# A change to a kernel

A Trainium2 kernel in Tile for eight cores. Each change is traced through the code before it is run; then its result is given, and at the end why.

## The inputs

From the reference program:

~~~python
D_MODEL = 1024
BATCH = 1
SEQ = 256
DEPTH = 1
MEM_LEN = 256
MOBA_HEADS = D_MODEL // 128
MOBA_HEAD_DIM = 64
MOBA_WIDTH = MOBA_HEADS * MOBA_HEAD_DIM
MOBA_BLOCK = 256
MOBA_TOPK = 3
MOBA_Q_CHUNK = 32
GLA_HEADS = 4
GLA_VAL_DIM = (D_MODEL // 2) // GLA_HEADS
GLA_KEY_DIM = GLA_VAL_DIM // 2
GLA_K_WIDTH = GLA_HEADS * GLA_KEY_DIM
GLA_V_WIDTH = GLA_HEADS * GLA_VAL_DIM
GLA_GATE_RANK = 16
GLA_GATE_TEMP = 16.0
GLA_CHUNK = 64
MIX_WIDTH = MOBA_WIDTH + GLA_V_WIDTH
IN_SPLITS = (MOBA_WIDTH, MOBA_WIDTH, MOBA_WIDTH, GLA_K_WIDTH, GLA_K_WIDTH, GLA_V_WIDTH, GLA_V_WIDTH, GLA_GATE_RANK)
IN_WIDTH = 3 * MOBA_WIDTH + 2 * GLA_K_WIDTH + 2 * GLA_V_WIDTH + GLA_GATE_RANK
XATTN_HEADS = 4
XATTN_HEAD_DIM = D_MODEL // XATTN_HEADS
D_FF = 4 * D_MODEL
LN_EPS = 1e-5
RMS_EPS = 1e-6
DEEPNORM_ALPHA = (2.0 * DEPTH) ** 0.25
DEEPNORM_BETA = (8.0 * DEPTH) ** -0.25
kernel_name = "hymba_moba_gla_deepnorm_layer"
_drawn_inputs = setup_float32
def setup_float32(seed: int = 0) -> dict:
    key = jax.random.key(0)
    ks = jax.random.split(key, 32)
    f32 = jnp.float32
    def nrm(k, shape, fan_in, gain=1.0):
        return jax.random.normal(k, shape, f32) * (gain * fan_in ** -0.5)
    L = DEPTH
    b = DEEPNORM_BETA
    in_gains = (1.0, 1.0, b, 1.0, 1.0, b, 1.0, 1.0)
    pieces = [nrm(ks[10 + i], (L, D_MODEL, w), D_MODEL, g) for i, (w, g) in enumerate(zip(IN_SPLITS, in_gains))]
    w_in = jnp.concatenate(pieces, axis=-1)
    xkv = jnp.concatenate([nrm(ks[20], (L, D_MODEL, D_MODEL), D_MODEL), nrm(ks[21], (L, D_MODEL, D_MODEL), D_MODEL, b)], axis=-1)
    return {
        "x": jax.random.normal(ks[0], (BATCH, SEQ, D_MODEL), f32),
        "mem": jax.random.normal(ks[1], (BATCH, MEM_LEN, D_MODEL), f32),
        "w_in": w_in,
        "w_gate_up": nrm(ks[2], (L, GLA_GATE_RANK, GLA_K_WIDTH), GLA_GATE_RANK),
        "b_gate": 0.1 * jax.random.normal(ks[3], (L, GLA_K_WIDTH), f32),
        "gla_norm_g": 1.0 + 0.02 * jax.random.normal(ks[4], (L, GLA_VAL_DIM), f32),
        "w_mix_o": nrm(ks[5], (L, MIX_WIDTH, D_MODEL), MIX_WIDTH, b),
        "ln1_g": 1.0 + 0.02 * jax.random.normal(ks[6], (L, D_MODEL), f32),
        "ln1_b": 0.02 * jax.random.normal(ks[7], (L, D_MODEL), f32),
        "w_xq": nrm(ks[8], (L, D_MODEL, D_MODEL), D_MODEL),
        "w_xkv": xkv,
        "w_xo": nrm(ks[9], (L, D_MODEL, D_MODEL), D_MODEL, b),
        "ln2_g": 1.0 + 0.02 * jax.random.normal(ks[22], (L, D_MODEL), f32),
        "ln2_b": 0.02 * jax.random.normal(ks[23], (L, D_MODEL), f32),
        "w_ff1": nrm(ks[24], (L, D_MODEL, D_FF), D_MODEL, b),
        "w_ff2": nrm(ks[25], (L, D_FF, D_MODEL), D_FF, b),
        "ln3_g": 1.0 + 0.02 * jax.random.normal(ks[26], (L, D_MODEL), f32),
        "ln3_b": 0.02 * jax.random.normal(ks[27], (L, D_MODEL), f32),
    }
def setup_float32(seed=0):
    import zlib
    import numpy as np
    out = dict(_drawn_inputs(seed))
    spreads = {}
    factors = {'w_gate_up': 2.839,
     'b_gate': 7.089,
     'gla_norm_g': 25.296,
     'ln1_g': 2.716,
     'ln1_b': 2.861,
     'ln2_g': 7.664,
     'ln2_b': 7.863,
     'ln3_g': 7.821,
     'ln3_b': 8.73}
    for name, (base, spread) in spreads.items():
        noise = np.random.default_rng([zlib.crc32(name.encode()), seed]).standard_normal(out[name].shape)
        drawn = base * np.exp(spread * noise) if base else spread * noise
        out[name] = __import__('jax').numpy.asarray(drawn.astype(out[name].dtype))
    for name, factor in factors.items():
        out[name] = (out[name] * factor).astype(out[name].dtype)
    return out
def setup_inputs():
    return {k: jnp.asarray(v).astype(jnp.bfloat16) for k, v in setup_float32(0).items()}
~~~

## The kernel

This version passes the check below. Parts that the changes do not touch are left out, as marked.

~~~python
import ml_dtypes
import numpy as np
import concourse.bass as bass
import concourse.tile as tile
from concourse import mybir
BF = mybir.dt.bfloat16
F32 = mybir.dt.float32
AF = mybir.ActivationFunctionType
OP = mybir.AluOpType
AX = mybir.AxisListType
ET = mybir.EngineType
CORES = ("core_a", "core_b", "hbm")
PAIRS = ("core_a", "core_b")
ALPHA = 2.0 ** 0.25
LN_EPS = 1e-5
RMS_EPS = 1e-6
def input_shard_spec():
    return {
        "w_gate_up": (None, None, PAIRS),
        "b_gate": (None, PAIRS),
        "w_mix_o": (None, None, CORES),
        "w_xq": (None, None, PAIRS),
        "w_xo": (None, PAIRS, None),
        "w_ff1": (None, None, CORES),
        "w_ff2": (None, CORES, None),
    }
def _consts():
    bf = ml_dtypes.bfloat16
    p = np.arange(128)
    c = np.zeros((128, 260), np.float32)
    c[:, 0:128] = np.eye(128)
    c[:, 128:192] = 1.0 / 128
    c[:, 192] = 1.0 / 1024
    c[:, 195] = 1.0 / 1024
    c[:, 196:260] = np.arange(64)[None, :] >= (p % 64)[:, None]
    d = np.zeros((128, 1408), np.float32)
    for g in range(4):
        for q in range(4):
            for r4 in range(4):
                d[4 * g + r4 : 128 : 16, 32 * (4 * g + q) + 2 * (4 * r4 + q)] = 1
    for r in range(16):
        for k in range(8):
            d[16 * k + r, 512 + 128 * (k % 2) + 2 * (4 * r + k // 2)] = 1
    for r in range(16):
        d[r, 768 + 8 * r : 776 + 8 * r] = 1
    for i in range(2):
        for q in range(4):
            d[4 * i + q, 896 + 128 * i + 2 * q : 1024 + 128 * i : 8] = 1
    f = np.zeros((128, 130), np.float32)
    for r in range(8):
        f[2 * r, 0] = 1
        f[2 * r + 1, 1] = 1
        d[2 * r, 1152:1280] = 1
        d[2 * r + 1, 1280:1408] = 1
    f[:, 2:130] = (p[:, None] // 8 == p[None, :] // 8) / 4.0
    al = np.zeros((8, 128, 384), np.float32)
    for h in range(8):
        slope = 2.0 ** (-8.0 * (h + 1) / 8)
        for ti, (off, n) in enumerate(((0, 128), (128, 256))):
            e = (ti * 128 + p)[:, None] - np.arange(n)[None, :]
            al[h, :, off : off + n] = np.where(e >= 0, -slope * e, -1e30)
    return c.astype(bf), d.astype(bf), f, al.astype(bf)
def kernel(tc, ins, outs):
    nc = tc.nc
    G = [list(range(8))]
    pid = nc.partition_id()
    hh = pid // 2
    half = pid % 2
    cb, cd, cf, cal = _consts()
    tcb, tcd = nc.inline_tensor(cb, name="cbf"), nc.inline_tensor(cd, name="cbf2")
    tcf, tal = nc.inline_tensor(cf, name="cf32"), nc.inline_tensor(cal, name="calibi")
    V, A, P, T, SY = nc.vector, nc.scalar, nc.gpsimd, nc.tensor, nc.sync
    L, H = slice(0, 64), slice(64, 128)
# ... lines 74 to 77 left out
    ):
        def S(name, shape, dt=BF):
            return sb.tile(shape, dt, name=name, tag=name)
        def ps(name):
            return pp.tile([128, 512], F32, name=name, tag="ps")
        def psb(name):
            return pp.tile([128, 1024], BF, name=name, tag="ps")
        def mm(out, lhsT, rhs, start=True, stop=True):
            T.matmul(out, lhsT, rhs, start=start, stop=stop)
# ... lines 87 to 94 left out
        outall = [S("outall%d" % a, [128, 8, 256]) for a in range(2)]
        FILL = S("FILL", [128, 1])
        V.memset(FILL[:], 0.0)
        C = S("C", [128, 260])
        X = S("X", [128, 2, 1024])
        WI = S("WI", [128, 8, 576])
        I = S("I", [128, 128])
        P.memset(I[:], 1.0)
        P.affine_select(I[:], I[:], [[-1, 128]], OP.is_equal, 0.0, base=0, channel_multiplier=1)
        I = I[:]
        ASD = S("ASD", [128, 2, 128])
        ASL = S("ASL", [128, 128])
        P.memset(ASD[:], 0.0)
        CE = S("CE", [128, 4], F32)
# ... lines 109 to 112 left out
        EPS, REPS, LOGEPS, SIXTY = (CE[:, i : i + 1] for i in range(4))
        fb = pf.tile([128, 512], F32, name="fb", tag="fb")
        def fill(n):
            for _ in range(n):
                mm(fb[:], FILL[:].to_broadcast([128, 128]), FILL[:].to_broadcast([128, 512]))
        def after(d, earlier):
            tc.add_manual_dep(
                d.ins,
                earlier.ins.name,
                mybir.DependencyInfo(mybir.DependencyClass.Sync, mybir.DependencyReason.DATA),
                reason="keep the rings free for the exchange",
            )
# ... lines 125 to 128 left out
        ):
            sems = list(cc.sems)
            def bcast(out, in_, **kw):
                s = sems.pop(0)
                inc = cc.remote_dma_broadcast_einops(out, in_, remote_sem=s, **kw)
                trig = cc.last_trigger
                cc.wait_inc(s, inc, acquire=[out])
                return trig
            x = ins["x"][:][0].rearrange("(t p) c -> p t c", p=128)
            w_in = ins["w_in"][:][0].rearrange("(k p) f -> p k f", p=128)
            SY.dma_start(out=X[:, 0, :], in_=x[:, 0, :])
            A.dma_start(out=X[:, 1, :], in_=x[:, 1, :])
            def wi(dst, n, src, eng=SY):
                eng.dma_start(out=WI[:, :, dst : dst + n], in_=w_in[:, :, bass.ds(src, n)])
            wi(256, 16, 3072, A)
            A.preload_act_table_set("natural_log_exp_and_others")
            wi(64, 64, 1536 + hh * 64)
            wi(0, 64, pid * 64)
            WG = S("WG", [16, 64])
            SY.dma_start(out=WG[:], in_=ins["w_gate_up"][:][0])
            BG = S("BG", [128, 1])
            SY.dma_start(out=BG[H, :], in_=ins["b_gate"][:].rearrange("o f -> f o"))
            wi(192, 64, 1792 + hh * 64)
            wi(128, 64, 512 + pid * 64)
            SY.dma_start(out=C[:, 128:260], in_=tcb[:, 128:260])
            wi(320, 64, 2560 + pid * 64)
            AL = S("AL", [128, 384])
            SY.dma_start(out=AL[:], in_=tal[bass.ds(pid, 1)].rearrange("o p f -> (o p) f"))
            wi(448, 64, 2048 + (pid + 1 - 2 * half) * 64)
            wi(512, 64, 2048 + pid * 64)
            wi(384, 64, 1024 + pid * 64)
            GN = S("GN", [128, 1])
            SY.dma_start(out=GN[H, :], in_=ins["gla_norm_g"][:][:, bass.ds(half * 64, 64)].rearrange("o f -> f o"))
            MEM = S("MEM", [128, 2, 1024])
            SY.dma_start(out=MEM[:], in_=ins["mem"][:][0].rearrange("(t p) c -> p t c", p=128))
            VR = S("VR", [32, 128])
            for i, n in enumerate(("ln1_g", "ln1_b", "ln2_g", "ln2_b")):
                SY.dma_start(out=VR[8 * i : 8 * i + 8], in_=ins[n][:].rearrange("o (k f) -> (o k) f", k=8))
            WM = S("WM", [128, 8, 128])
            wm = ins["w_mix_o"][:][0]
            SY.dma_start(out=WM[L], in_=wm[0:512].rearrange("(k p) f -> p k f", p=64))
            SY.dma_start(out=WM[H], in_=wm[512:1024].rearrange("(k p) f -> p k f", p=64))
            xkv = ins["w_xkv"][:][0].rearrange("(k p) f -> p k f", p=128)
            wq = ins["w_xq"][:][0].rearrange("(k p) f -> p k f", p=128)
            WQ = S("WQ", [128, 8, 256])
            WK = S("WK", [128, 8, 256])
            WV = S("WV", [128, 8, 256])
            SY.dma_start(out=WK[:], in_=xkv[:, :, bass.ds(hh * 256, 256)])
            SY.dma_start(out=WQ[:, 0:4], in_=wq[:, 0:4])
            F = S("F", [16, 2], F32)
            FB = S("FB", [16, 256])
            E0, E1 = C[:, 192:194], C[:, 194:196]
            TRI = C[:, 196:260].bitcast(mybir.dt.uint16)
            SEL2, SELM, SELE, SEL2B = F[:, 0:2], FB[:, 0:128], FB[:, 128:256], FB[:, 0:256:128]
            def flip(dst, src, r, g, copy):
                t = psb("flip")
                for i in range(4):
                    k = 4 * g + i
                    T.transpose(t[:, i * 128 : i * 128 + 128], src[:, r, k * 128 : k * 128 + 128], I)
                return lambda: copy(
                    dst[:, 4 * g : 4 * g + 4, r * 128 : r * 128 + 128], t[:, 0:512].rearrange("p (k r) -> p k r", k=4)
                )
            fill(5)
            XT = S("XT", [128, 8, 256])
            for r in range(2):
                for g in range(2):
                    flip(XT, X, r, g, A.copy if g > r else V.tensor_copy)()
            gp = ps("gp")
            for k in range(8):
                mm(gp[0:16, 0:256], WI[:, k, 256:272], XT[:, k, :], start=k == 0, stop=k == 7)
            BGF = S("BGF", [128, 1], F32)
            V.tensor_copy(BGF[H], BG[H])
            GLR = S("GLR", [16, 256])
            A.copy(GLR[:], gp[0:16, 0:256])
            zp = ps("zp")
            mm(zp[H, 0:256], WG[:], GLR[:])
            ZA = S("ZA", [128, 256], F32)
            ZM = S("ZM", [128, 256], F32)
            A.activation(ZA[H], zp[H, 0:256], AF.Abs, bias=BGF[H])
            V.tensor_scalar(ZM[H], zp[H, 0:256], BGF[H], 0.0, OP.add, OP.min)
            ZE = S("ZE", [128, 256], F32)
            A.activation(ZE[H], ZA[H], AF.Exp, scale=-1.0)
            ZL = S("ZL", [128, 256], F32)
            A.activation(ZL[H], ZE[H], AF.Ln, bias=1.0)
            B = S("B", [128, 256], F32)
            V.tensor_tensor_scan(B[H], ZM[H], ZL[H], 0.0, OP.add, OP.subtract)
            def proj(name, lo):
                t = ps(name)
                for k in range(8):
                    mm(t[:, 0:256], WI[:, k, lo : lo + 128], XT[:, k, :], start=k == 0, stop=k == 7)
                return t
            ap_ = proj("ap", 0)
            bp_ = proj("bp", 128)
            rp = ps("rp")
            def gate(ks):
                for k in ks:
                    mm(rp[H, 0:256], WI[:, k, 320:384], XT[:, k, :], start=k == 0, stop=k == 7)
            gate(range(4))
            QK = S("QK", [64, 2, 256])
            A.mul(QK[:, 0], ap_[L, 0:256], 0.125)
            A.copy(QK[:, 1], bp_[L, 0:256])
            sp = ps("sp")
            mm(sp[:, 0:128], I, AL[:, 0:128], stop=False)
            mm(sp[:, 128:384], I, AL[:, 128:384], start=False, stop=False)
            mm(sp[:, 0:128], QK[:, 0, 0:128], QK[:, 1, 0:128], start=False, stop=False)
            mm(sp[:, 128:384], QK[:, 0, 128:256], QK[:, 1, :], start=False)
            gate(range(4, 8))
            D = S("D", [128, 256], F32)
            D2 = S("D2", [128, 4, 128], F32)
            ch = lambda a: a.rearrange("p (c t) -> p c t", c=4)
            pr = lambda a: a.rearrange("p (i t) -> p i t", i=2)
            up = lambda a: a.rearrange("p (i u t) -> p i u t", i=2, u=2)
            ref = up(B[H])[:, :, 0, 63:64].to_broadcast([64, 2, 64])
            V.tensor_tensor(ch(D[H]), ch(B[H]), ch(B[H])[:, :, 31:32].to_broadcast([64, 4, 64]), OP.subtract)
            P.tensor_tensor(pr(D2[H, 0]), up(B[H])[:, :, 1], ref, OP.subtract)
            P.tensor_tensor(pr(D2[H, 1]), ref, up(B[H])[:, :, 0], OP.subtract)
            V.tensor_scalar(D[H], D[H], 1280.0, -1280.0, OP.min, OP.max)
            V.tensor_scalar(D2[H, 2], B[H, 128:256], B[H, 127:128], None, OP.subtract)
            V.tensor_scalar(D2[H, 3], B[H, 0:128], B[H, 127:128], -1.0, OP.subtract, OP.mult)
            EX = S("EX", [128, 2, 256], F32)
            E2 = S("E2", [128, 4, 128], F32)
            A.activation(EX[H, 0], D[H], AF.Exp, scale=1.0 / 16)
            A.activation(EX[H, 1], D[H], AF.Exp, scale=-1.0 / 16)
            A.activation(E2[H], D2[H], AF.Exp, scale=1.0 / 16)
            NM = [S("NM%d" % i, [128, 1], F32) for i in range(2)]
            SM = [S("SM%d" % i, [128, 1], F32) for i in range(2)]
            RS = [S("RS%d" % i, [128, 1], F32) for i in range(2)]
            PE_ = [S("PE_%d" % i, [128, 128 + 128 * i]) for i in range(2)]
            PN = S("PN", [128, 384])
            parts = ((0, 128), (128, 256))
            VV = S("VV", [128, 2, 128])
            VA = S("VA", [128, 2, 64])
            for i, (o, n) in enumerate(parts):
                V.tensor_reduce(NM[i][:], sp[:, o : o + n], AX.X, OP.max, negate=True)
            def weights(i):
                o, n = parts[i]
                A.activation(PE_[i][:], sp[:, o : o + n], AF.Exp, bias=NM[i][:], accum_out=SM[i][:])
            def normed(i):
                o, n = parts[i]
                V.reciprocal(RS[i][:], SM[i][:])
                V.tensor_scalar(PN[:, o : o + n], PE_[i][:], RS[i][:], 1.0 / ALPHA, OP.mult, OP.mult)
            GNF = S("GNF", [128, 1], F32)
            RC = S("RC", [128, 256], F32)
            SG = S("SG", [128, 256], F32)
            A.activation(RC[H], rp[H, 0:256], AF.Relu, bias=SIXTY[H])
            weights(0)
            A.activation(RC[H], RC[H], AF.Exp, scale=-1.0, bias=SIXTY[H])
            QD = S("QD", [128, 2, 256])
            V.scalar_tensor_tensor(QD[H, 0], ap_[H, 0:256], 0.125, EX[H, 0], OP.mult, OP.mult)
            V.tensor_tensor(QD[H, 1], bp_[H, 0:256], EX[H, 1], OP.mult)
            Q2 = S("Q2", [128, 4, 128])
            V.scalar_tensor_tensor(pr(Q2[H, 0]), up(ap_[H, 0:256])[:, :, 1], 0.125, pr(E2[H, 0]), OP.mult, OP.mult)
            V.tensor_tensor(pr(Q2[H, 1]), up(bp_[H, 0:256])[:, :, 0], pr(E2[H, 1]), OP.mult)
            V.scalar_tensor_tensor(Q2[H, 2], ap_[H, 128:256], 0.125, E2[H, 2], OP.mult, OP.mult)
            V.tensor_tensor(Q2[H, 3], bp_[H, 0:128], E2[H, 3], OP.mult)
            vg = ps("vg")
            def vgla(r):
                for k in range(8):
                    mm(vg[:, r * 128 : r * 128 + 128], XT[:, k, r * 128 : r * 128 + 128], WI[:, k, 448:576], start=k == 0, stop=k == 7)
            va = {}
            def vmoba(r):
                if r == 0:
                    va[0] = ps("va")
                for k in range(8):
                    mm(va[0][:, r * 64 : r * 64 + 64], XT[:, k, r * 128 : r * 128 + 128], WI[:, k, 384:448], start=k == 0, stop=k == 7)
            vgla(0)
            ad, al = ps("ad"), ps("al")
            for b in range(2):
                for u in range(2):
                    c = slice(128 * b + 64 * u, 128 * b + 64 * u + 64)
                    mm(ad[64 * u : 64 * u + 64, 64 * b : 64 * b + 64], QD[H, 1, c], QD[H, 0, c])
            vgla(1)
            for b in range(2):
                mm(fb[0:64, 64 * b : 64 + 64 * b], Q2[H, 1, 64 * b : 64 * b + 64], Q2[H, 0, 64 * b : 64 * b + 64])
            mm(al[:, 0:128], Q2[H, 3], Q2[H, 2])
            va = ps("va")
            for r in range(2):
                for k in range(8):
                    mm(va[:, r * 64 : r * 64 + 64], XT[:, k, r * 128 : r * 128 + 128], WI[:, k, 384:448], start=k == 0, stop=k == 7)
            A.activation(RC[H], RC[H], AF.Ln, bias=1.0)
            A.copy(VV[:], vg[:, 0:256].rearrange("p (r e) -> p r e", r=2))
            A.copy(ASL[:], al[:, 0:128])
            A.activation(RC[H], RC[H], AF.Exp, scale=-1.0)
            weights(1)
            for u in range(2):
                hs = slice(64 * u, 64 * u + 64)
                V.copy_predicated(ASD[hs, :, 64 * u : 64 * u + 64], TRI[hs].unsqueeze(1).to_broadcast([64, 2, 64]), pr(ad[hs, 0:128]))
            V.tensor_copy(ASD[0:64, :, 64:128], pr(fb[0:64, 0:128]))
            op_ = ps("op")
            mm(op_[:, 0:128], VV[:, 0], ASD[:, 0], stop=False)
            mm(op_[:, 128:256], VV[:, 0], ASL[:], start=False, stop=False)
            mm(op_[:, 128:256], VV[:, 1], ASD[:, 1], start=False)
            MT = S("MT", [128, 8, 256])
            flips = [flip(MT, MEM, 0, g, V.tensor_copy) for g in range(2)]
            OSQ = S("OSQ", [128, 256])
            A.activation(OSQ[:], op_[:, 0:256], AF.Square)
            V.tensor_scalar(GNF[H], GN[H], 1.0 / ALPHA, None, OP.mult)
            normed(0)
            V.tensor_copy(VA[:], va[:, 0:128].rearrange("p (r e) -> p r e", r=2))
            V.scalar_tensor_tensor(SG[H], rp[H, 0:256], GNF[H], RC[H], OP.mult, OP.mult)
            normed(1)
            mp = ps("mp")
            mm(mp[H, 0:256], C[:, 128:192], OSQ[:])
            pt = psb("pt")
            for i in range(3):
                T.transpose(pt[:, i * 128 : i * 128 + 128], PN[:, i * 128 : i * 128 + 128], I)
            RO = S("RO", [128, 256], F32)
            V.tensor_tensor(RO[H], op_[H, 0:256], SG[H], OP.mult)
            PT = S("PT", [128, 384])
            V.tensor_copy(PT[:], pt[:, 0:384])
            flips[0]()
            LM = S("LM", [128, 256], F32)
            A.activation(LM[H], mp[H, 0:256], AF.Ln, bias=REPS[H])
            A.activation(LM[H], LM[H], AF.Exp, scale=-0.5)
            MIX = S("MIX", [128, 256])
            flips += [flip(MT, MEM, 1, g, A.copy) for g in range(2)]
            mo = ps("mo")
            mm(mo[L, 0:256], VA[:, 0], PT[:, 0:256], stop=False)
            mm(mo[L, 128:256], VA[:, 1], PT[:, 256:384], start=False)
            i_mix = V.tensor_tensor(MIX[H], RO[H], LM[H], OP.mult)
            bcast(mixall[H], MIX[H], repeat="R p f -> S p R f")
            A.copy(MIX[L], mo[L, 0:256])
            bcast(mixall[L], MIX[L], repeat="R p f -> S p R f")
            after(SY.dma_start(out=WQ[:, 4:8], in_=wq[:, 4:8]), i_mix)
            SY.dma_start(out=WV[:], in_=xkv[:, :, bass.ds(1024 + hh * 256, 256)])
            SY.dma_start(out=F[:], in_=tcf[0:16, 0:2])
            SY.dma_start(out=FB[:], in_=tcd[0:16, 1152:1408])
            C2 = S("C2", [128, 28, 32])
            CS = S("CS", [8, 256])
            RV = S("RV", [8, 256])
            G2R = S("G2R", [128, 2, 128])
            BQ = S("BQ", [128, 128], F32)
            WO = S("WO", [128, 2, 1024])
# ... lines 362 to 368 left out
            VC = S("VC", [128, 32])
            V.tensor_copy(VC[:], vp_[:, 0:32])
            VF = S("VF", [128, 3], F32)
            V.tensor_copy(VF[:].unsqueeze(2), VC[:, 0:24].rearrange("p (i k) -> p i k", k=8)[:, :, bass.ds(pid, 1)])
            GB1 = S("GB1", [128, 8, 2])
            GB2 = S("GB2", [128, 8, 2])
            for i, t in enumerate((GB1, GB2)):
                V.tensor_scalar(t[:, :, 0], VC[:, 16 * i : 16 * i + 8], -1.0, None, OP.mult)
                V.tensor_copy(t[:, :, 1], VC[:, 16 * i + 8 : 16 * i + 16])
            for f in flips[1:]:
                f()
            KT = S("KT", [128, 2, 256])
            VM = S("VM", [128, 2, 256])
            def keys(d):
                t = ps("kt")
                for k in range(8):
                    mm(t[:, 0:256], WK[:, k, d * 128 : d * 128 + 128], MT[:, k, :], start=k == 0, stop=k == 7)
                A.mul(KT[:, d], t[:, 0:256], 1.0 / 16)
            vm = {}
            def values(m, ks=range(8)):
                if ks[0] == 0:
                    vm[m] = ps("vm")
                for k in ks:
                    mm(vm[m][:, 0:256], MT[:, k, m * 128 : m * 128 + 128], WV[:, k, :], start=k == 0, stop=k == 7)
                if ks[-1] == 7:
                    A.copy(VM[:, m], vm[m][:, 0:256])
# ... lines 395 to 402 left out
            def sums(name, sq, yb):
                t = ps(name + "p")
                mm(t[0:2, 0:256], E1, sq[:], stop=False)
                mm(t[0:2, 0:256], E0, yb[:], start=False)
                st = S(name, [2, 256], F32)
                return st, V.tensor_copy(st[:], t[0:2, 0:256])
# ... lines 409 to 413 left out
            for d in range(2):
                for k in range(8):
                    mm(gb[:, 2 * d : 2 * d + 2], WQ[:, k, d * 128 : d * 128 + 128], GB1[:, k, :], start=k == 0, stop=k == 7)
            BQC = S("BQC", [128, 4])
            V.tensor_copy(BQC[:], gb[:, 0:4])
            st1, i_st1 = sums("st1", sq1, yb1)
            bcast(st1all[:], st1[:], repeat="R p f -> S (R p) f")
            after(SY.dma_start(out=WO[:], in_=wo), i_st1)
            SY.dma_start(out=W1[:], in_=w1)
            SY.dma_start(out=C2[:], in_=tcd[:, 0:896].rearrange("p (i m) -> p i m", i=28))
            SY.dma_start(out=CS[:], in_=tcd[0:8, 896:1152])
            for i, n in enumerate(("ln3_g", "ln3_b")):
                SY.dma_start(out=RV[4 * i : 4 * i + 4], in_=ins[n][:].rearrange("o (q f) -> (o q) f", q=4))
            for i, n in enumerate(("ln2_g", "ln2_b")):
                SY.dma_start(out=G2R[:, i, :], in_=ins[n][:][:, bass.ds(pid * 128, 128)].to_broadcast([128, 128]))
            SY.dma_start(out=BQ[:], in_=tcf[:, 2:130])
# ... lines 430 to 434 left out
            BA = S("BA", [128, 2, 256], F32)
# ... lines 436 to 438 left out
            QT = S("QT", [128, 2, 128])
            def query(d):
                for k in range(8):
                    mm(qp[d][:, 0:128], WQ[:, k, d * 128 : d * 128 + 128], v1all[:, k, mine], start=k == 0, stop=k == 7)
                (A.copy if d == 0 else V.tensor_copy)(QT[:, d], qp[d][:, 0:128])
# ... lines 444 to 447 left out
            def split(st):
                hi, lo = S("STH", [16, 256]), S("STL", [16, 256])
                P.tensor_copy(hi[:], st[:])
                P.tensor_tensor(lo[:], st[:], hi[:], OP.subtract)
                return hi, lo
            STH, STL = split(st1all)
# ... lines 454 to 462 left out
            XW = S("XW", [128, 256], F32)
# ... lines 464 to 472 left out
            XA = S("XA", [128, 256], F32)
            XB = S("XB", [128, 256], F32)
            XS = S("XS", [128, 256], F32)
            V.scalar_tensor_tensor(XS[:], xs[:, 0:256], rs1[:, 2:3], XW[:], OP.mult, OP.add)
            XM = S("XM", [128, 1], F32)
            XR = S("XR", [128, 1], F32)
            V.tensor_reduce(XM[:], XS[:], AX.X, OP.max, negate=True)
            XP = S("XP", [128, 256])
# ... lines 481 to 490 left out
            XPT = S("XPT", [128, 2, 128])
# ... lines 492 to 498 left out
            XO = S("XO", [128, 2, 128])
# ... lines 500 to 504 left out
            ATT = S("ATT", [128, 8, 128])
# ... lines 506 to 520 left out
            GWC = S("GWC", [128, 8])
# ... lines 522 to 525 left out
            GW = S("GW", [2, 512])
# ... lines 527 to 536 left out
            for a in range(2):
                if a == 0:
                    A.mul(V2[:, hs_[a]], y2[a][:, 0:128], VF[:, 2:3])
                else:
                    V.tensor_scalar(V2[:, hs_[a]], y2[a][:, 0:128], VF[:, 2:3], None, OP.mult)
                bcast(v2all[a][:], V2[:, hs_[a]], repeat="R p f -> S p R f")
            sq2, yb2 = S("sq2", [128, 256]), S("yb2", [128, 256])
            for a in range(2):
                A.activation(sq2[:, hs_[a]], y2[a][:, 0:128], AF.Square)
                V.tensor_copy(yb2[:, hs_[a]], y2[a][:, 0:128])
            st2, i_st2 = sums("st2", sq2, yb2)
            after(SY.dma_start(out=W2[:, 2:4], in_=w2[:, 2:4]), i_st2)
            bcast(st2all[:], st2[:], repeat="R p f -> S (R p) f")
            STH, STL = split(st2all)
            G2A = S("G2A", [128, 2, 128])
            V.tensor_scalar(G2A[:], G2R[:], ALPHA, None, OP.mult)
            MSR = S("MSR", [2, 256])
            u0 = ps("u0")
            u1 = [ps("u1%d" % j) for j in range(2)]
            HS = [S("HS%d" % a, [128, 4, 128]) for a in range(2)]
            def u_at(f, a):
                return u0[:, f * 128 : f * 128 + 128] if a == 0 else u1[f // 2][:, f % 2 * 128 : f % 2 * 128 + 128]
            def ff1(a, f):
                for k in range(8):
                    first = k == 0 and (f == 0 or (a == 1 and f == 2))
                    mm(u_at(f, a), W1[:, k, f * 128 : f * 128 + 128], v2all[a][:, k, :], start=first, stop=False)
            def correct(a, f):
                mm(u_at(f, a), GW[:, f * 128 : f * 128 + 128], MSR[:, hs_[a]], start=False, stop=f == 3 or (a == 1 and f == 1))
            def square(a, j):
                ur = S("ur%d%d" % (a, j), [128, 2, 128])
                src = u0[:, 256 * j : 256 * j + 256] if a == 0 else u1[j][:, 0:256]
                A.activation(ur[:], src.rearrange("p (f r) -> p f r", f=2), AF.Relu)
                V.tensor_tensor(HS[a][:, 2 * j : 2 * j + 2], ur[:], ur[:], OP.mult)
            PART = [S("PART%d" % a, [128, 1024]) for a in range(2)]
            f2 = {}
            def ff2(a, n, fs, at=0, w=256):
                if fs[0] == 0:
                    f2[a, n, at] = ps("f2")
                t = f2[a, n, at]
                cs = slice(256 * n + at, 256 * n + at + w)
                for f in fs:
                    mm(t[:, 0:w], HS[a][:, f], W2[:, f, cs], start=f == 0, stop=f == 3)
                if fs[-1] == 3:
                    (V.tensor_copy if n % 2 == 0 or at else A.copy)(PART[a][:, cs], t[:, 0:w])
            t = ps("rows")
            for i in range(2):
                mm(t[:, 256 * i : 256 * i + 256], CS[:, 128 * i : 128 * i + 128], RV[:])
            ROWS = S("ROWS", [128, 2, 256])
            A.copy(ROWS[:], t[:].rearrange("p (i f) -> p i f", i=2))
            y2t = psb("y2t")
            for a in range(2):
                T.transpose(y2t[:, hs_[a]], yb2[:, hs_[a]], I)
            for f in range(4):
                ff1(0, f)
# ... lines 591 to 599 left out
            V.tensor_scalar(s2[:, :, 2], s2[:, :, 2], LN_EPS / ALPHA**2, None, OP.add)
            A.activation(s2[:, :, 3], s2[:, :, 2], AF.Ln)
            A.activation(s2[:, :, 3], s2[:, :, 3], AF.Exp, scale=0.5)
            V.tensor_copy(sb2[:, :, 0], s2[:, :, 0])
            V.tensor_copy(sb2[:, :, 1], s2[:, :, 3])
            ff1(1, 0)
            ff1(1, 1)
            msp = psb("msp")
            for a in range(2):
                T.transpose(msp[0:2, hs_[a]], sb2[:, a], I)
            V.tensor_copy(MSR[:], msp[0:2, 0:256])
            X2 = S("X2", [128, 2, 130])
            XC = S("XC", [128, 2, 128], F32)
            P.memset(X2[:, :, 129:130], 0.0)
            def residual_rows(a):
                V.scalar_tensor_tensor(X2[:, a, 128:129], s2[:, a, 2:3], LN_EPS, s2[:, a, 2:3], OP.mult, OP.mult)
                V.tensor_scalar(XC[:, a], y2t[:, hs_[a]], s2[:, a, 0:1], s2[:, a, 3:4], OP.subtract, OP.mult)
                V.tensor_tensor(XC[:, a], XC[:, a], G2A[:, 0], OP.mult)
                V.scalar_tensor_tensor(X2[:, a, 0:128], G2A[:, 1], s2[:, a, 2:3], XC[:, a], OP.mult, OP.add)
            ff1(1, 2)
            for f in range(4):
                correct(0, f)
            square(0, 0)
            square(0, 1)
# ... lines 624 to 641 left out
            BS = [S("BS%d" % a, [128, 8], F32) for a in range(2)]
# ... lines 643 to 645 left out
            def residual(a):
                for kk in range(2):
                    mm(
                        y3[a][:, 128 * kk : 128 * kk + 128],
                        C3[:, 512 + 128 * kk : 640 + 128 * kk],
                        x2all[:, a, 0:128],
                        start=kk == 0,
                        stop=False,
                    )
                mm(y3[a][:, 256:257], C3[:, 768:896], x2all[:, a, 128:129], start=False, stop=False)
# ... lines 656 to 670 left out
            def moments(a):
                mm(cp[a][:, 0:2], BQ[:], BS[a][:, 6:8])
                V.tensor_copy(f3[a][:, 0:1], cp[a][:, 0:1])
                V.scalar_tensor_tensor(f3[a][:, 2:3], f3[a][:, 0:1], f3[a][:, 0:1], cp[a][:, 1:2], OP.mult, OP.subtract, reverse1=True)
                A.activation(f3[a][:, 2:3], f3[a][:, 2:3], AF.Ln, bias=f3[a][:, 3:4])
                A.activation(f3[a][:, 2:3], f3[a][:, 2:3], AF.Exp, scale=-0.5)
            def centre(a):
                V.scalar_tensor_tensor(Y3[a][:], y3[a][:, 0:256], f3[a][:, 0:1], ROWS[:, 0], OP.subtract, OP.mult)
            def scale(a):
                V.scalar_tensor_tensor(Z3[a][:], Y3[a][:], f3[a][:, 2:3], ROWS[:, 1], OP.mult, OP.add)
                bcast(outall[a][0::2], Z3[a][0::2], repeat="R p f -> S p R f")
# ... lines 682 to 695 left out
~~~

## The check

Each version is built for the chip and then run in the instruction-level simulator with its race detector on. The run must end, and the outputs must be finite and agree with the reference within bounds. A version can fail by a data race, a semaphore race, a deadlock, NaN or inf, wrong values, a read of memory that it has not written, or a refusal by the build. The simulator fills memory that was never written with NaN and refuses most reads of bytes that still belong to an earlier tile. Tile gives a tile its slot at its first write; tiles of one tag take their slots in the order in which the code first writes them, while other ready work may be reordered; a deadlock over slots is found when the kernel is built. The race detector takes semaphore waits and drains, with what follows from them, as order. Queue order serves between TensorE's matmuls and transposes, except in the row-tile case below; on another engine it does not order a compute instruction's write after an earlier compute instruction's read, whatever the distance. It also counts as data races, when nothing orders them, two engines on one PSUM bank and 32-partition quadrant, reads included; two matmuls from different row tiles of one tiling mode into one bank and quadrant; and two Pool instructions in which different Q7 cores both read or both write the same 16 partitions, the cores being counted from each operand's start partition. A wait on an engine's compute instruction covers its earlier compute instructions. Most reads of SBUF or PSUM bytes last written under another tensor's name are refused, padding included.

## Change 1, to the kernel above

~~~diff
--- before.py
+++ after.py
@@ -142,21 +142,22 @@
                 eng.dma_start(out=WI[:, :, dst : dst + n], in_=w_in[:, :, bass.ds(src, n)])
             wi(256, 16, 3072, A)
             A.preload_act_table_set("natural_log_exp_and_others")
-            wi(64, 64, 1536 + hh * 64)
             wi(0, 64, pid * 64)
+            wi(64, 64, 512 + pid * 64)
             WG = S("WG", [16, 64])
             SY.dma_start(out=WG[:], in_=ins["w_gate_up"][:][0])
             BG = S("BG", [128, 1])
-            SY.dma_start(out=BG[H, :], in_=ins["b_gate"][:].rearrange("o f -> f o"))
+            for p in (L, H):
+                A.dma_start(out=BG[p, :], in_=ins["b_gate"][:].rearrange("o f -> f o"))
+            wi(128, 64, 1536 + hh * 64)
             wi(192, 64, 1792 + hh * 64)
-            wi(128, 64, 512 + pid * 64)
-            SY.dma_start(out=C[:, 128:260], in_=tcb[:, 128:260])
-            wi(320, 64, 2560 + pid * 64)
             AL = S("AL", [128, 384])
             SY.dma_start(out=AL[:], in_=tal[bass.ds(pid, 1)].rearrange("o p f -> (o p) f"))
             wi(448, 64, 2048 + (pid + 1 - 2 * half) * 64)
             wi(512, 64, 2048 + pid * 64)
+            wi(320, 64, 2560 + pid * 64)
             wi(384, 64, 1024 + pid * 64)
+            SY.dma_start(out=C[:, 128:260], in_=tcb[:, 128:260])
             GN = S("GN", [128, 1])
             SY.dma_start(out=GN[H, :], in_=ins["gla_norm_g"][:][:, bass.ds(half * 64, 64)].rearrange("o f -> f o"))
             MEM = S("MEM", [128, 2, 1024])
@@ -174,7 +175,6 @@
             WK = S("WK", [128, 8, 256])
             WV = S("WV", [128, 8, 256])
             SY.dma_start(out=WK[:], in_=xkv[:, :, bass.ds(hh * 256, 256)])
-            SY.dma_start(out=WQ[:, 0:4], in_=wq[:, 0:4])
             F = S("F", [16, 2], F32)
             FB = S("FB", [16, 256])
             E0, E1 = C[:, 192:194], C[:, 194:196]
@@ -197,59 +197,58 @@
             for k in range(8):
                 mm(gp[0:16, 0:256], WI[:, k, 256:272], XT[:, k, :], start=k == 0, stop=k == 7)
             BGF = S("BGF", [128, 1], F32)
-            V.tensor_copy(BGF[H], BG[H])
+            V.tensor_copy(BGF[:], BG[:])
             GLR = S("GLR", [16, 256])
             A.copy(GLR[:], gp[0:16, 0:256])
+            mq = ps("mq")
+            def moba(ks):
+                for k in ks:
+                    mm(mq[:, 0:256], WI[:, k, 0:128], XT[:, k, :], start=k == 0, stop=k == 7)
+            def halves(name, lo):
+                t = ps(name)
+                for k in range(8):
+                    for b, p in enumerate((L, H)):
+                        mm(t[p, 0:128], WI[:, k, lo : lo + 64], XT[:, k, 128 * b : 128 * b + 128], start=k == 0, stop=k == 7)
+                return t
+            moba(range(5))
             zp = ps("zp")
-            mm(zp[H, 0:256], WG[:], GLR[:])
-            ZA = S("ZA", [128, 256], F32)
-            ZM = S("ZM", [128, 256], F32)
-            A.activation(ZA[H], zp[H, 0:256], AF.Abs, bias=BGF[H])
-            V.tensor_scalar(ZM[H], zp[H, 0:256], BGF[H], 0.0, OP.add, OP.min)
-            ZE = S("ZE", [128, 256], F32)
-            A.activation(ZE[H], ZA[H], AF.Exp, scale=-1.0)
-            ZL = S("ZL", [128, 256], F32)
-            A.activation(ZL[H], ZE[H], AF.Ln, bias=1.0)
-            B = S("B", [128, 256], F32)
-            V.tensor_tensor_scan(B[H], ZM[H], ZL[H], 0.0, OP.add, OP.subtract)
-            def proj(name, lo):
-                t = ps(name)
-                for k in range(8):
-                    mm(t[:, 0:256], WI[:, k, lo : lo + 128], XT[:, k, :], start=k == 0, stop=k == 7)
-                return t
-            ap_ = proj("ap", 0)
-            bp_ = proj("bp", 128)
-            rp = ps("rp")
-            def gate(ks):
-                for k in ks:
-                    mm(rp[H, 0:256], WI[:, k, 320:384], XT[:, k, :], start=k == 0, stop=k == 7)
-            gate(range(4))
+            mm(zp[L, 0:128], WG[:], GLR[:, 0:128])
+            mm(zp[H, 0:128], WG[:], GLR[:, 128:256])
+            moba(range(5, 8))
+            gq = halves("gq", 128)
+            gk = halves("gk", 192)
             QK = S("QK", [64, 2, 256])
-            A.mul(QK[:, 0], ap_[L, 0:256], 0.125)
-            A.copy(QK[:, 1], bp_[L, 0:256])
+            ZA = S("ZA", [128, 128], F32)
+            ZM = S("ZM", [128, 128], F32)
+            A.activation(ZA[:], zp[:, 0:128], AF.Abs, bias=BGF[:])
+            V.tensor_scalar(ZM[:], zp[:, 0:128], BGF[:], 0.0, OP.add, OP.min)
+            V.tensor_scalar(QK[:, 0], mq[L, 0:256], 0.125, None, OP.mult)
+            V.tensor_copy(QK[:, 1], mq[H, 0:256])
+            ZE = S("ZE", [128, 128], F32)
+            A.activation(ZE[:], ZA[:], AF.Exp, scale=-1.0)
+            ZL = S("ZL", [128, 128], F32)
+            A.activation(ZL[:], ZE[:], AF.Ln, bias=1.0)
+            B = S("B", [128, 128], F32)
+            V.tensor_tensor_scan(B[:], ZM[:], ZL[:], 0.0, OP.add, OP.subtract)
             sp = ps("sp")
             mm(sp[:, 0:128], I, AL[:, 0:128], stop=False)
             mm(sp[:, 128:384], I, AL[:, 128:384], start=False, stop=False)
             mm(sp[:, 0:128], QK[:, 0, 0:128], QK[:, 1, 0:128], start=False, stop=False)
             mm(sp[:, 128:384], QK[:, 0, 128:256], QK[:, 1, :], start=False)
-            gate(range(4, 8))
-            D = S("D", [128, 256], F32)
-            D2 = S("D2", [128, 4, 128], F32)
-            ch = lambda a: a.rearrange("p (c t) -> p c t", c=4)
-            pr = lambda a: a.rearrange("p (i t) -> p i t", i=2)
-            up = lambda a: a.rearrange("p (i u t) -> p i u t", i=2, u=2)
-            ref = up(B[H])[:, :, 0, 63:64].to_broadcast([64, 2, 64])
-            V.tensor_tensor(ch(D[H]), ch(B[H]), ch(B[H])[:, :, 31:32].to_broadcast([64, 4, 64]), OP.subtract)
-            P.tensor_tensor(pr(D2[H, 0]), up(B[H])[:, :, 1], ref, OP.subtract)
-            P.tensor_tensor(pr(D2[H, 1]), ref, up(B[H])[:, :, 0], OP.subtract)
-            V.tensor_scalar(D[H], D[H], 1280.0, -1280.0, OP.min, OP.max)
-            V.tensor_scalar(D2[H, 2], B[H, 128:256], B[H, 127:128], None, OP.subtract)
-            V.tensor_scalar(D2[H, 3], B[H, 0:128], B[H, 127:128], -1.0, OP.subtract, OP.mult)
-            EX = S("EX", [128, 2, 256], F32)
-            E2 = S("E2", [128, 4, 128], F32)
-            A.activation(EX[H, 0], D[H], AF.Exp, scale=1.0 / 16)
-            A.activation(EX[H, 1], D[H], AF.Exp, scale=-1.0 / 16)
-            A.activation(E2[H], D2[H], AF.Exp, scale=1.0 / 16)
+            D = S("D", [128, 128], F32)
+            D2 = S("D2", [128, 256], F32)
+            ch = lambda a: a.rearrange("p (c t) -> p c t", c=2)
+            V.tensor_tensor(ch(D[:]), ch(B[:]), ch(B[:])[:, :, 31:32].to_broadcast([128, 2, 64]), OP.subtract)
+            P.tensor_scalar(D2[:, 0:64], B[:, 64:128], B[:, 63:64], None, OP.subtract)
+            P.tensor_scalar(D2[:, 64:128], B[:, 0:64], B[:, 63:64], -1.0, OP.subtract, OP.mult)
+            P.tensor_copy(D2[H, 128:256], B[H])
+            V.tensor_scalar(D[:], D[:], 1280.0, -1280.0, OP.min, OP.max)
+            V.tensor_scalar(D2[L, 128:256], B[L], B[L, 127:128], -1.0, OP.subtract, OP.mult)
+            EX = S("EX", [128, 2, 128], F32)
+            E2 = S("E2", [128, 256], F32)
+            A.activation(EX[:, 0], D[:], AF.Exp, scale=1.0 / 16)
+            A.activation(EX[:, 1], D[:], AF.Exp, scale=-1.0 / 16)
+            A.activation(E2[:], D2[:], AF.Exp, scale=1.0 / 16)
             NM = [S("NM%d" % i, [128, 1], F32) for i in range(2)]
             SM = [S("SM%d" % i, [128, 1], F32) for i in range(2)]
             RS = [S("RS%d" % i, [128, 1], F32) for i in range(2)]
@@ -267,20 +266,16 @@
                 o, n = parts[i]
                 V.reciprocal(RS[i][:], SM[i][:])
                 V.tensor_scalar(PN[:, o : o + n], PE_[i][:], RS[i][:], 1.0 / ALPHA, OP.mult, OP.mult)
-            GNF = S("GNF", [128, 1], F32)
-            RC = S("RC", [128, 256], F32)
-            SG = S("SG", [128, 256], F32)
-            A.activation(RC[H], rp[H, 0:256], AF.Relu, bias=SIXTY[H])
-            weights(0)
-            A.activation(RC[H], RC[H], AF.Exp, scale=-1.0, bias=SIXTY[H])
-            QD = S("QD", [128, 2, 256])
-            V.scalar_tensor_tensor(QD[H, 0], ap_[H, 0:256], 0.125, EX[H, 0], OP.mult, OP.mult)
-            V.tensor_tensor(QD[H, 1], bp_[H, 0:256], EX[H, 1], OP.mult)
-            Q2 = S("Q2", [128, 4, 128])
-            V.scalar_tensor_tensor(pr(Q2[H, 0]), up(ap_[H, 0:256])[:, :, 1], 0.125, pr(E2[H, 0]), OP.mult, OP.mult)
-            V.tensor_tensor(pr(Q2[H, 1]), up(bp_[H, 0:256])[:, :, 0], pr(E2[H, 1]), OP.mult)
-            V.scalar_tensor_tensor(Q2[H, 2], ap_[H, 128:256], 0.125, E2[H, 2], OP.mult, OP.mult)
-            V.tensor_tensor(Q2[H, 3], bp_[H, 0:128], E2[H, 3], OP.mult)
+            QD = S("QD", [128, 2, 128])
+            V.scalar_tensor_tensor(QD[:, 0], gq[:, 0:128], 0.125, EX[:, 0], OP.mult, OP.mult)
+            V.tensor_tensor(QD[:, 1], gk[:, 0:128], EX[:, 1], OP.mult)
+            Q2 = S("Q2", [128, 2, 64])
+            Q3 = S("Q3", [64, 2, 128])
+            V.scalar_tensor_tensor(Q2[:, 0], gq[:, 64:128], 0.125, E2[:, 0:64], OP.mult, OP.mult)
+            V.tensor_tensor(Q2[:, 1], gk[:, 0:64], E2[:, 64:128], OP.mult)
+            V.scalar_tensor_tensor(Q3[:, 0], gq[H, 0:128], 0.125, E2[H, 128:256], OP.mult, OP.mult)
+            V.tensor_tensor(Q3[:, 1], gk[L, 0:128], E2[L, 128:256], OP.mult)
+            pr = lambda a: a.rearrange("p (i t) -> p i t", i=2)
             vg = ps("vg")
             def vgla(r):
                 for k in range(8):
@@ -291,25 +286,31 @@
                     va[0] = ps("va")
                 for k in range(8):
                     mm(va[0][:, r * 64 : r * 64 + 64], XT[:, k, r * 128 : r * 128 + 128], WI[:, k, 384:448], start=k == 0, stop=k == 7)
+            GNF = S("GNF", [128, 1], F32)
+            RC = S("RC", [128, 256], F32)
+            SG = S("SG", [128, 256], F32)
+            rp = ps("rp")
+            def gate(ks):
+                for k in ks:
+                    mm(rp[H, 0:256], WI[:, k, 320:384], XT[:, k, :], start=k == 0, stop=k == 7)
             vgla(0)
+            vgla(1)
             ad, al = ps("ad"), ps("al")
-            for b in range(2):
+            for b, p in enumerate((L, H)):
                 for u in range(2):
-                    c = slice(128 * b + 64 * u, 128 * b + 64 * u + 64)
-                    mm(ad[64 * u : 64 * u + 64, 64 * b : 64 * b + 64], QD[H, 1, c], QD[H, 0, c])
-            vgla(1)
-            for b in range(2):
-                mm(fb[0:64, 64 * b : 64 + 64 * b], Q2[H, 1, 64 * b : 64 * b + 64], Q2[H, 0, 64 * b : 64 * b + 64])
-            mm(al[:, 0:128], Q2[H, 3], Q2[H, 2])
-            va = ps("va")
-            for r in range(2):
-                for k in range(8):
-                    mm(va[:, r * 64 : r * 64 + 64], XT[:, k, r * 128 : r * 128 + 128], WI[:, k, 384:448], start=k == 0, stop=k == 7)
-            A.activation(RC[H], RC[H], AF.Ln, bias=1.0)
+                    c = slice(64 * u, 64 * u + 64)
+                    mm(ad[c, 64 * b : 64 * b + 64], QD[p, 1, c], QD[p, 0, c])
+            gate(range(4))
+            for b, p in enumerate((L, H)):
+                mm(fb[0:64, 64 * b : 64 + 64 * b], Q2[p, 1], Q2[p, 0])
+            mm(al[:, 0:128], Q3[:, 1], Q3[:, 0])
+            gate(range(4, 8))
+            weights(0)
+            weights(1)
             A.copy(VV[:], vg[:, 0:256].rearrange("p (r e) -> p r e", r=2))
             A.copy(ASL[:], al[:, 0:128])
-            A.activation(RC[H], RC[H], AF.Exp, scale=-1.0)
-            weights(1)
+            A.activation(RC[H], rp[H, 0:256], AF.Relu, bias=SIXTY[H])
+            A.activation(RC[H], RC[H], AF.Exp, scale=-1.0, bias=SIXTY[H])
             for u in range(2):
                 hs = slice(64 * u, 64 * u + 64)
                 V.copy_predicated(ASD[hs, :, 64 * u : 64 * u + 64], TRI[hs].unsqueeze(1).to_broadcast([64, 2, 64]), pr(ad[hs, 0:128]))
@@ -318,39 +319,45 @@
             mm(op_[:, 0:128], VV[:, 0], ASD[:, 0], stop=False)
             mm(op_[:, 128:256], VV[:, 0], ASL[:], start=False, stop=False)
             mm(op_[:, 128:256], VV[:, 1], ASD[:, 1], start=False)
-            MT = S("MT", [128, 8, 256])
-            flips = [flip(MT, MEM, 0, g, V.tensor_copy) for g in range(2)]
             OSQ = S("OSQ", [128, 256])
             A.activation(OSQ[:], op_[:, 0:256], AF.Square)
+            A.activation(RC[H], RC[H], AF.Ln, bias=1.0)
             V.tensor_scalar(GNF[H], GN[H], 1.0 / ALPHA, None, OP.mult)
-            normed(0)
-            V.tensor_copy(VA[:], va[:, 0:128].rearrange("p (r e) -> p r e", r=2))
-            V.scalar_tensor_tensor(SG[H], rp[H, 0:256], GNF[H], RC[H], OP.mult, OP.mult)
-            normed(1)
+            va = ps("va")
+            for r in range(2):
+                for k in range(8):
+                    mm(va[:, r * 64 : r * 64 + 64], XT[:, k, r * 128 : r * 128 + 128], WI[:, k, 384:448], start=k == 0, stop=k == 7)
             mp = ps("mp")
             mm(mp[H, 0:256], C[:, 128:192], OSQ[:])
+            normed(0)
+            normed(1)
             pt = psb("pt")
             for i in range(3):
                 T.transpose(pt[:, i * 128 : i * 128 + 128], PN[:, i * 128 : i * 128 + 128], I)
+            MT = S("MT", [128, 8, 256])
+            flips = [flip(MT, MEM, 0, g, V.tensor_copy) for g in range(2)]
+            A.activation(RC[H], RC[H], AF.Exp, scale=-1.0)
+            V.tensor_copy(VA[:], va[:, 0:128].rearrange("p (r e) -> p r e", r=2))
+            PT = S("PT", [128, 384])
+            V.tensor_copy(PT[:], pt[:, 0:384])
+            V.scalar_tensor_tensor(SG[H], rp[H, 0:256], GNF[H], RC[H], OP.mult, OP.mult)
             RO = S("RO", [128, 256], F32)
             V.tensor_tensor(RO[H], op_[H, 0:256], SG[H], OP.mult)
-            PT = S("PT", [128, 384])
-            V.tensor_copy(PT[:], pt[:, 0:384])
-            flips[0]()
             LM = S("LM", [128, 256], F32)
             A.activation(LM[H], mp[H, 0:256], AF.Ln, bias=REPS[H])
             A.activation(LM[H], LM[H], AF.Exp, scale=-0.5)
             MIX = S("MIX", [128, 256])
-            flips += [flip(MT, MEM, 1, g, A.copy) for g in range(2)]
             mo = ps("mo")
             mm(mo[L, 0:256], VA[:, 0], PT[:, 0:256], stop=False)
             mm(mo[L, 128:256], VA[:, 1], PT[:, 256:384], start=False)
+            flips += [flip(MT, MEM, 1, g, A.copy) for g in range(2)]
             i_mix = V.tensor_tensor(MIX[H], RO[H], LM[H], OP.mult)
             bcast(mixall[H], MIX[H], repeat="R p f -> S p R f")
             A.copy(MIX[L], mo[L, 0:256])
             bcast(mixall[L], MIX[L], repeat="R p f -> S p R f")
-            after(SY.dma_start(out=WQ[:, 4:8], in_=wq[:, 4:8]), i_mix)
-            SY.dma_start(out=WV[:], in_=xkv[:, :, bass.ds(1024 + hh * 256, 256)])
+            wv = xkv[:, :, bass.ds(1024 + hh * 256, 256)]
+            after(SY.dma_start(out=WQ[:], in_=wq), i_mix)
+            SY.dma_start(out=WV[:, 0:4], in_=wv[:, 0:4])
             SY.dma_start(out=F[:], in_=tcf[0:16, 0:2])
             SY.dma_start(out=FB[:], in_=tcd[0:16, 1152:1408])
             C2 = S("C2", [128, 28, 32])
@@ -375,7 +382,7 @@
             for i, t in enumerate((GB1, GB2)):
                 V.tensor_scalar(t[:, :, 0], VC[:, 16 * i : 16 * i + 8], -1.0, None, OP.mult)
                 V.tensor_copy(t[:, :, 1], VC[:, 16 * i + 8 : 16 * i + 16])
-            for f in flips[1:]:
+            for f in flips:
                 f()
             KT = S("KT", [128, 2, 256])
             VM = S("VM", [128, 2, 256])
@@ -418,7 +425,8 @@
             V.tensor_copy(BQC[:], gb[:, 0:4])
             st1, i_st1 = sums("st1", sq1, yb1)
             bcast(st1all[:], st1[:], repeat="R p f -> S (R p) f")
-            after(SY.dma_start(out=WO[:], in_=wo), i_st1)
+            after(SY.dma_start(out=WV[:, 4:8], in_=wv[:, 4:8]), i_st1)
+            SY.dma_start(out=WO[:], in_=wo)
             SY.dma_start(out=W1[:], in_=w1)
             SY.dma_start(out=C2[:], in_=tcd[:, 0:896].rearrange("p (i m) -> p i m", i=28))
             SY.dma_start(out=CS[:], in_=tcd[0:8, 896:1152])
@@ -540,6 +548,11 @@
                 else:
                     V.tensor_scalar(V2[:, hs_[a]], y2[a][:, 0:128], VF[:, 2:3], None, OP.mult)
                 bcast(v2all[a][:], V2[:, hs_[a]], repeat="R p f -> S p R f")
+            t = ps("rows")
+            for i in range(2):
+                mm(t[:, 256 * i : 256 * i + 256], CS[:, 128 * i : 128 * i + 128], RV[:])
+            ROWS = S("ROWS", [128, 2, 256])
+            A.copy(ROWS[:], t[:].rearrange("p (i f) -> p i f", i=2))
             sq2, yb2 = S("sq2", [128, 256]), S("yb2", [128, 256])
             for a in range(2):
                 A.activation(sq2[:, hs_[a]], y2[a][:, 0:128], AF.Square)
@@ -577,12 +590,7 @@
                 for f in fs:
                     mm(t[:, 0:w], HS[a][:, f], W2[:, f, cs], start=f == 0, stop=f == 3)
                 if fs[-1] == 3:
-                    (V.tensor_copy if n % 2 == 0 or at else A.copy)(PART[a][:, cs], t[:, 0:w])
-            t = ps("rows")
-            for i in range(2):
-                mm(t[:, 256 * i : 256 * i + 256], CS[:, 128 * i : 128 * i + 128], RV[:])
-            ROWS = S("ROWS", [128, 2, 256])
-            A.copy(ROWS[:], t[:].rearrange("p (i f) -> p i f", i=2))
+                    (V.tensor_copy if a == 1 and (n % 2 == 0 or at) else A.copy)(PART[a][:, cs], t[:, 0:w])
             y2t = psb("y2t")
             for a in range(2):
                 T.transpose(y2t[:, hs_[a]], yb2[:, hs_[a]], I)
@@ -604,10 +612,6 @@
             V.tensor_copy(sb2[:, :, 1], s2[:, :, 3])
             ff1(1, 0)
             ff1(1, 1)
-            msp = psb("msp")
-            for a in range(2):
-                T.transpose(msp[0:2, hs_[a]], sb2[:, a], I)
-            V.tensor_copy(MSR[:], msp[0:2, 0:256])
             X2 = S("X2", [128, 2, 130])
             XC = S("XC", [128, 2, 128], F32)
             P.memset(X2[:, :, 129:130], 0.0)
@@ -617,6 +621,10 @@
                 V.tensor_tensor(XC[:, a], XC[:, a], G2A[:, 0], OP.mult)
                 V.scalar_tensor_tensor(X2[:, a, 0:128], G2A[:, 1], s2[:, a, 2:3], XC[:, a], OP.mult, OP.add)
             ff1(1, 2)
+            msp = psb("msp")
+            for a in range(2):
+                T.transpose(msp[0:2, hs_[a]], sb2[:, a], I)
+            V.tensor_copy(MSR[:], msp[0:2, 0:256])
             for f in range(4):
                 correct(0, f)
             square(0, 0)
~~~

### Trace

1. Hunks in the diff's order:
   - Loads: the `WI` column layout becomes 0 MoBA q, 64 MoBA k, 128 GLA q, 192 GLA k. `BG` is loaded to both halves from the A queue. The `C` and gate loads move later, and `WQ[:, 0:4]` is dropped here.
   - Gate block: new `mq`, `gq` and `gk` (tag "ps"), and `zp` is split over L and H. `B`, `D`, `ZA`, `ZM`, `ZE`, `ZL` become [128,128] and `D2` becomes [128,256].
   - `QD` is [128,2,128], `Q2` is [128,2,64], and `Q3` [64,2,128] is new.
   - Attention: `ad` and `fb` are now fed from L and H, `al` from `Q3`; `rp`, the gate, `weights`, `va` and the flips move.
   - `WQ` is loaded whole after `i_mix`; `WV` is split, its second half after `i_st1`.
   - All four flips are evacuated later.
   - `ROWS` and `msp` move, and the engine choice for `PART` changes.

2. Loads. `wi(64, 64, 512 + pid*64)` brings k, and `wi(128, 64, 1536 + hh*64)` and `wi(192, 64, 1792 + hh*64)` bring GLA q and k. `moba` uses columns 0:128, so `mq[L]` is q and `mq[H]` is k. `halves("gq", 128)` and `halves("gk", 192)` read the other two. The columns agree with their readers. `BG[p]` is written for L and H before `V.tensor_copy(BGF[:], BG[:])`, so all 128 partitions are initialised.

3. `zp` and `halves`. `mm(zp[L, 0:128], WG[:], GLR[:, 0:128])` and the H twin both contract over partitions 0:16: one row tile, with column tiles 0 and 64. In `halves`, K=128, so there is one row tile again. The L and H groups open together, but they sit in quadrants 0-1 and 2-3. The Trainium skill's PSUM page makes `first_mm` clear only the bank × quadrants written, so the interleaved groups keep their sums. These close.

4. Gate arithmetic. The scan now restarts at position 128, with L holding tokens 0..127 and H tokens 128..255. For query u=1 in a block, `D2[:, 0:64] = B[:, 64:128] - B[:, 63:64]`; for key u=0, `D2[:, 64:128] = (B[:, 0:64] - B63) * -1`. Across blocks, the key side on L is `(B - B127) * -1` and the query side on H is `B[H]`, whose sum starts after token 127. The products equal the old exponents. `E2[:]` reads all 256 columns: 0:128 on all partitions, plus 128:256 from the P copy on H and the V op on L. Nothing unwritten is read.

5. Pool instructions. `P.tensor_scalar(D2[:, 64:128], ...)` starts at partition 0, so core 4 serves partitions 64..79. `P.tensor_copy(D2[H, 128:256], B[H])` starts at 64, so by the check's counting core 0 serves partitions 64..79. Both read `B` and write `D2` on those partitions. The columns written are disjoint, but `B[H, 63:64]` and `B[H, 0:64]` are read by both. The wait for `B` is on V's scan and is the same for all three; no wait on the previous Pool instruction is printed between them. By the check's wording this pair is suspect, though whether disjoint written columns count is not settled.

6. `QK[:, 1]` from `mq[H, 0:256]`: a VectorE copy with one PSUM input and an output starting at partition 0. Only one tensor input comes from PSUM, and K=64 for both `QK` operands starting at 0. `sp` mixes K=128 and K=64 matmuls in one bank, but those are different tiling modes, and K=128 at row 0 was followed by K=64 at row 0 before as well. No different row tiles of one mode appear there.

7. `ad`: `for b, p in enumerate((L, H))`, `mm(ad[c, 64*b : 64*b+64], QD[p, 1, c], QD[p, 0, c])`. By hand:
   - b=0,u=0: contraction partitions 0..63, output partitions 0..63, columns 0..63; tile (0,0), 64×64.
   - b=0,u=1: contraction 0..63, output 64..127; tile (0,64).
   - b=1,u=0: contraction 64..127, output 0..63, columns 64..127; tile (64,0).
   - b=1,u=1: contraction 64..127, output 64..127; tile (64,64).

   The first and third write one bank, quadrants 0-1, from row tiles 0 and 64 of the same 64×64 mode. The second and fourth do so in quadrants 2-3. The old lines read `QD[H, 1, c]` for every b, hence a single row tile.

8. Does any line order them? Between the first and the third lies only one other matmul of the same block. The operands `QD[:, 0]` and `QD[:, 1]` are VectorE results that all four need alike, so no wait on a TensorE completion arises in between. Tile adds only queue order between two TensorE instructions that write one tile, and the check accepts queue order except across row tiles of one tiling mode in one bank and quadrant. The Trainium skill's PSUM page says different row tiles may not access one bank at the same time, that software must synchronise them, and that it measured `PSUM_COLLISION` or silently wrong sums. Disjoint columns do not help, since the rule is per bank × quadrant. The suspicion stands.

9. `fb` repeats it: `mm(fb[0:64, 64*b : 64+64*b], Q2[p, 1], Q2[p, 0])`. For b=0 the contraction is 0..63, for b=1 it is 64..127, both into `fb` partitions 0..63, back to back. Old code used `Q2[H, ...]` twice. `al` has one matmul, with `Q3` at partitions 0..63, and closes.

10. Remaining places. `ps` first writes run `mq, zp, gq, gk, sp, vg, ad, rp, al, op, va, mp, pt`, two flips, `mo`, two flips. `VA` and `PT` are copied on V before `mo` needs a slot, and `rp`, `op_` and `mp` go with `SG`, `RO` and `LM`. The pool's depth is in the left-out lines, so a slot total cannot be formed; the four held flips are released by `for f in flips: f()`. `WV[:, 4:8]` and `WQ` are written before the printed readers in program order. `ROWS` moves with its loads of `CS` and `RV` already issued. `msp` is written before `correct(0, f)` reads `MSR`. `RC` keeps its chain Relu, Exp, Ln, Exp with `SG` after it.

11. Weighing: the values are algebraically right and no unwritten read was found. The `ad` pair, and then the `fb` pair, put two row tiles of one mode into one bank and quadrant with no wait between them on any schedule that keeps them adjacent; the Pool pair of step 5 would be the same class. The forecast is a data race, flagged at the Pool pair or at `ad`.

Verdict before the run: it fails with a data race (chance of passing: 5 in 100).

### Result

The version failed with a data race.

~~~text
concourse.bass_interp.WorkerRaceCondition: Worker process crashed during simulation: 1 (exit code 1), 2 (exit code 1), 3 (exit code 1), 4 (exit code 1), 5 (exit code 1), 6 (exit code 1), 7 (exit code 1), 8 (exit code 1)
Worker 1 raised bass_rust.PsumBankConflict: PSUM bank conflict (core 0): PE WRITE(ad_345) and the earlier PE WRITE(ad_345) both use PSUM bank 1, partitions 0-31, and nothing orders them: the earlier instruction is PE instruction #184 and engine PE is only synchronized with PE instructions through #150. PSUM collision: two Tensor Engine matmuls from different row tiles (stationary operands at SBUF partitions 0 and 64, tiling mode 64x64) write the same PSUM bank quadrant (partitions 0-63 and 0-63) without ordering. The PE array runs different row tiles of one tiling mode concurrently; on trn2 th [cut]
Prior Instruction I-347 :  PE Matmult out=[dt.float32@ad_345_set:[[512, 64], [1, 64]]] in=[dt.bfloat16@QD_315_set:[[256, 64], [1, 64]], dt.bfloat16@QD_315_set+128:[[256, 64], [1, 64]]] start_tensor_calc=True stop_tensor_calc=True tile_size=(64, 64) tile_position=(0, 0) ldweights=False  layer=timed_kernel
Current Instruction I-349 :  PE Matmult out=[dt.float32@ad_345_set+64:[[512, 64], [1, 64]]] in=[dt.bfloat16@QD_315_set+16384:[[256, 64], [1, 64]], dt.bfloat16@QD_315_set+16512:[[256, 64], [1, 64]]] start_tensor_calc=True stop_tensor_calc=True tile_size=(64, 64) tile_position=(64, 0) ldweights=False  layer=timed_kernel
Prior Instruction Traceback:
File "kernel.py", line 302, in kernel
mm(ad[c, 64 * b : 64 * b + 64], QD[p, 1, c], QD[p, 0, c])
File "kernel.py", line 86, in mm
T.matmul(out, lhsT, rhs, start=start, stop=stop)
~~~

## Why change 1 failed

Another version passed the same check. Against the failing version (the hunks that bear on the fault; 4 others are left out):

~~~diff
--- before.py
+++ after.py
@@ -295,14 +294,15 @@
                     mm(rp[H, 0:256], WI[:, k, 320:384], XT[:, k, :], start=k == 0, stop=k == 7)
             vgla(0)
             vgla(1)
-            ad, al = ps("ad"), ps("al")
+            ad, al = [ps("ad%d" % b) for b in range(2)], ps("al")
             for b, p in enumerate((L, H)):
                 for u in range(2):
                     c = slice(64 * u, 64 * u + 64)
-                    mm(ad[c, 64 * b : 64 * b + 64], QD[p, 1, c], QD[p, 0, c])
+                    mm(ad[b][c, 0:64], QD[p, 1, c], QD[p, 0, c])
             gate(range(4))
+            near = (al[0:64, 128:192], fb[0:64, 0:64])
             for b, p in enumerate((L, H)):
-                mm(fb[0:64, 64 * b : 64 + 64 * b], Q2[p, 1], Q2[p, 0])
+                mm(near[b], Q2[p, 1], Q2[p, 0])
             mm(al[:, 0:128], Q3[:, 1], Q3[:, 0])
             gate(range(4, 8))
             weights(0)
@@ -311,10 +311,12 @@
             A.copy(ASL[:], al[:, 0:128])
             A.activation(RC[H], rp[H, 0:256], AF.Relu, bias=SIXTY[H])
             A.activation(RC[H], RC[H], AF.Exp, scale=-1.0, bias=SIXTY[H])
-            for u in range(2):
-                hs = slice(64 * u, 64 * u + 64)
-                V.copy_predicated(ASD[hs, :, 64 * u : 64 * u + 64], TRI[hs].unsqueeze(1).to_broadcast([64, 2, 64]), pr(ad[hs, 0:128]))
-            V.tensor_copy(ASD[0:64, :, 64:128], pr(fb[0:64, 0:128]))
+            for b in range(2):
+                V.copy_predicated(
+                    ASD[:, b].rearrange("p (u t) -> p u t", u=2), TRI, ad[b][:, 0:64].unsqueeze(1).to_broadcast([128, 2, 64])
+                )
+            for b in range(2):
+                V.tensor_copy(ASD[0:64, b, 64:128], near[b])
             op_ = ps("op")
             mm(op_[:, 0:128], VV[:, 0], ASD[:, 0], stop=False)
             mm(op_[:, 128:256], VV[:, 0], ASL[:], start=False, stop=False)
~~~

The message names the pair: `mm(ad[c, 64 * b : 64 * b + 64], QD[p, 1, c], QD[p, 0, c])` with b=0 (I-347, stationary operand at partition 0, tile (0,0)) and b=1 (I-349, partition 64, tile (64,0)). Both write `ad` partitions 0-63, columns 0-63 and 64-127 of one PSUM bank, in tiling mode 64x64. All four matmuls need only the VectorE results in `QD`, so nothing makes the later wait for the earlier: it is PE #184, and PE is synchronized with PE only through #150.

The deciding rule is in the message and on the Trainium skill's PSUM page: queue order does not cover two row tiles of one mode in one bank and quadrant, disjoint columns included. In the first kernel `QD[H, 1, c]` and `QD[H, 0, c]` served both blocks, so there was one row tile.

The repair cures it: `ps("ad%d" % b)` gives each row tile its own bank and `mm(ad[b][c, 0:64], ...)` writes there. `near` sends the `fb` pair's two row tiles to `al` and `fb`, and the two `copy_predicated` calls read `ad[b]`.

A chip can be harmed too: for two such writes into one bank and quadrant the page measured error 1004 from four fp32 columns per matmul upward, and here there are 64 (this kernel itself: not run on a chip).

The trace in hindsight. Steps 7 and 8 decided it: contraction partitions 0..63 against 64..127 into the same output partitions of one bank, with no wait between, which is I-347 against I-349.

Step 9's second fault, the `fb` pair, was not reached in this run; by the same rule it stands in the failing version, and the passing one removes it through `near`.

Step 5 left the Pool pair open on `D2[:, 64:128]` and `D2[H, 128:256]`. The message does not name it. Four hunks of the passing version are not printed, so its pass does not show whether those lines were kept, and the check's view of the pair stays open.

Step 10 gave no slot total, because the pool's depth is in the left-out lines. Its words on `WV[:, 4:8]` are unchecked in the same way: the only printed reader is the body of `values`, and the calls of `values` are not printed.

To carry over. When a change spreads an operand over partitions 0-63 and 64-127, list for each matmul the stationary operand's start partition and the output's bank and quadrant. Two row tiles of one tiling mode that write the same quadrant need separate banks, or a wait or an explicit drain, even with disjoint columns.
